# A change to a kernel

A Trainium2 kernel in raw Bass. Each change is traced through the code before it is run; then its result is given, and at the end why.

## The inputs

From the reference program:

~~~python
D_MODEL = 2048
BATCH = 1
SEQ = 256
DEPTH = 1
CHUNK = 64
EPS = 1e-6
GMLP_BLOCK = 128
GMLP_WIDTH = D_MODEL // 2
GMLP_GROUPS = 8
GMLP_GROUP_DIM = GMLP_WIDTH // GMLP_GROUPS
HEAD_DIM = 64
N_Q_HEADS = 16
N_KV_HEADS = 4
GQA_GROUP = N_Q_HEADS // N_KV_HEADS
WINDOW = 128
WINDOW_CHUNKS = WINDOW // CHUNK
Q_WIDTH = N_Q_HEADS * HEAD_DIM
KV_WIDTH = N_KV_HEADS * HEAD_DIM
N_BUCKETS = 32
MAX_DISTANCE = 128
D_FF = 4 * D_MODEL
CONV_WIDTH = 3
OFF_U = 0
OFF_V = OFF_U + GMLP_WIDTH
OFF_Q = OFF_V + GMLP_WIDTH
OFF_K = OFF_Q + Q_WIDTH
OFF_KV = OFF_K + KV_WIDTH
OFF_GA = OFF_KV + KV_WIDTH
OFF_GB = OFF_GA + D_MODEL
IN_COLS = OFF_GB + D_MODEL
kernel_name = "hybrid_gmlp_swa_sink_block"
_drawn_inputs = setup_inputs
def setup_inputs(seed: int = 0) -> dict:
    key = jax.random.key(seed)
    ks = jax.random.split(key, 20)
    f32 = jnp.float32
    nrm = lambda k, shp, sc: jax.random.normal(k, shp, f32) * sc
    return {
        "x": nrm(ks[0], (BATCH, SEQ, D_MODEL), 1.0),
        "ln_pre_mix": 1.0 + nrm(ks[1], (D_MODEL,), 0.05),
        "w_in": nrm(ks[2], (D_MODEL, IN_COLS), D_MODEL ** -0.5),
        "ln_v_g": 1.0 + nrm(ks[3], (GMLP_WIDTH,), 0.05),
        "ln_v_b": nrm(ks[4], (GMLP_WIDTH,), 0.02),
        "w_spatial": nrm(ks[5], (GMLP_GROUPS, GMLP_BLOCK, GMLP_BLOCK), GMLP_BLOCK ** -0.5),
        "b_spatial": 1.0 + nrm(ks[6], (GMLP_GROUPS, GMLP_BLOCK), 0.1),
        "rel_bias": nrm(ks[7], (N_BUCKETS, N_Q_HEADS), 0.2),
        "sinks": nrm(ks[8], (N_Q_HEADS,), 0.5),
        "w_a_out": nrm(ks[9], (GMLP_WIDTH, D_MODEL), GMLP_WIDTH ** -0.5),
        "w_b_out": nrm(ks[10], (Q_WIDTH, D_MODEL), Q_WIDTH ** -0.5),
        "w_o": nrm(ks[11], (D_MODEL, D_MODEL), D_MODEL ** -0.5),
        "ln_post_mix": 1.0 + nrm(ks[12], (D_MODEL,), 0.05),
        "ln_pre_ffn": 1.0 + nrm(ks[13], (D_MODEL,), 0.05),
        "w_up": nrm(ks[14], (D_MODEL, 2 * D_FF), D_MODEL ** -0.5),
        "conv_w": nrm(ks[15], (CONV_WIDTH, 2 * D_FF), CONV_WIDTH ** -0.5),
        "w_down": nrm(ks[16], (D_FF, D_MODEL), D_FF ** -0.5),
        "ln_post_ffn": 1.0 + nrm(ks[17], (D_MODEL,), 0.05),
    }
def setup_inputs(seed=0):
    import zlib
    import numpy as np
    out = dict(_drawn_inputs(seed))
    spreads = {}
    factors = {'ln_v_b': 5.617, 'sinks': 8.0}
    for name, (base, spread) in spreads.items():
        noise = np.random.default_rng([zlib.crc32(name.encode()), seed]).standard_normal(out[name].shape)
        drawn = base * np.exp(spread * noise) if base else spread * noise
        out[name] = __import__('jax').numpy.asarray(drawn.astype(out[name].dtype))
    for name, factor in factors.items():
        out[name] = (out[name] * factor).astype(out[name].dtype)
    return out
~~~

## The kernel

This version passes the check below. Parts that the changes do not touch are left out, as marked.

~~~python
import math
from contextlib import ExitStack
import concourse.bass as bass
from concourse import mybir
ALU = mybir.AluOpType
ACT = mybir.ActivationFunctionType
AX = mybir.AxisListType
F32 = mybir.dt.float32
F32R = mybir.dt.float32r
P = 128
S = 256
T = S // P
D = 2048
# ... lines 14 to 24 left out
FF = 4 * D
EPS = 1e-6
OFF_V = GW
OFF_Q = 2 * GW
OFF_GA = OFF_Q + QW + 2 * KVW
REL = 192
UNIT = 2048
HALF = UNIT // 2
RAW = 4
RING = 4
# ... lines 35 to 40 stand in the diff
N_GATE = N_U + 2 * 2 * GW // GC
N_Y = N_GATE + 2 * 2 * 2 * D // GC
N_WO = N_Y + 2 * 2 * D // GC
N_UP = N_WO + 2 * KD
N_DOWN = N_UP + 2 * 2 * 2 * FF // GC
N_END = N_DOWN + 2 * FF // P
G_QKV = 0
# ... lines 48 to 51 left out
G_END = G_UP + 2 * FF // GC
XPIECES = ((0, 1), (1, 2), (2, 3), (3, 4), (4, 8), (8, 16))
def block_program(nc, x, x_t, pre_gains, w_in, ln_v_g, ln_v_b, w_spatial, b_spatial, rel_bias, sinks, w_a_out, w_b_out,
                  w_o, ln_post_mix, w_up, conv_w, w_down, ln_post_ffn, bucket_onehot, out):
# ... lines 56 to 58 left out
    token_forms = nc.dram_tensor("token_forms", (STORED, P, 12 * P), F32, kind="Internal").ap()
# ... lines 60 to 62 left out
    with ExitStack() as ctx:
# ... lines 64 to 67 left out
        raw = sb("raw", [P, RAW, UNIT])
# ... lines 69 to 79 left out
        convw = sb("convw", [P, 3, 2 * FF // P])
# ... lines 81 to 87 left out
        arena = sb("arena", [P, 24640])
        def region(at, *shape):
            size = math.prod(shape)
            v = arena[:, at:at + size]
            names = "abc"[:len(shape)]
            if len(shape) > 1:
                v = v.rearrange(f"p ({' '.join(names)}) -> p {' '.join(names)}", **dict(zip(names, shape)))
            return v
# ... lines 96 to 122 left out
        junk_mix = region(13696, 2 * T, SW)
# ... lines 124 to 130 left out
        ffT = region(4096, FF // P, S)
# ... lines 132 to 136 left out
        yn = [region(20480, T, SW), region(4096, T, SW)]
        forms = actT[:].rearrange("p k a s -> p (k a s)")
        B1, B2, BT, BLK = 0, 512, 1536, 512
        b_hi, b_lo = forms[:, 0:7 * BLK], forms[:, 7 * BLK:14 * BLK]
        s_hi, s_lo = forms[:, 7168:7680], forms[:, 7680:8192]
        a_hi, a_lo = a_parts[:, 0, :], a_parts[:, 1, :]
        staged_forms = xs[:].rearrange("p r a s -> p (r a s)")
        st_x_hi, st_x_lo = (staged_forms[:, i * 512:(i + 1) * 512].rearrange("p (k s) -> p k s", k=2) for i in (0, 1))
# ... lines 145 to 150 stand in the diff
            return unit.sweep.src[:, unit.k:unit.k + 2, :].rearrange("p k s -> p (k s)")[:, P:4 * P]
        def part_of_actT(k):
            return actT[:, k:k + 2, :, :].rearrange("p k a s -> p (k a s)")
        EARLY = 2
        early_hi = [part_of_actT(8 + 4 * h) for h in range(EARLY)]
        early_lo = [part_of_actT(10 + 4 * h) for h in range(EARLY)]
        ps = ctx.enter_context(nc.psum_tensor("ps", [P, 8, 512], F32))
        raw_landed = [sem(f"raw_landed{i}") for i in range(RAW)]
# ... lines 159 to 165 left out
        small = {k: sem(f"{k}_landed") for k in ("relb", "onehot", "gains", "convw", "ws", "sink", "bsp",
                                                 "lnvg", "lnvb", "gain", "gain2")}
# ... lines 168 to 172 left out
        lo_ready = sem("lo_ready")
# ... lines 174 to 225 left out
        form_summed = sem("form_summed")
        form_hi = sem("form_hi")
# ... lines 228 to 245 left out
        WARM, WARM_OUT = 28, 29
        ROOT, RECIP = 32, 64
        MAX, TOP, SHIFT, SINKEXP, SUM, DEN, RDEN = range(7)
        ATT = (10, 9)
        SHIFTED = (6, 5)
        XC = 512
        WARM_PASSES = 9
        SUMS, HALVES_HI = 7, 5
        class Sweep:
            def __init__(self, index, start, units, sevens, src, sums, s123, s4, p_bank, behind=None):
                self.index, self.start, self.units, self.sevens = index, start, units, sevens
                self.src, self.sums, self.s123, self.s4, self.p_bank = src, sums, s123, s4, p_bank
                self.place = behind.place + 2 * (behind.units - len(behind.sevens)) if behind else 0
                self.ring_start = behind.ring_start if behind else start
                self.middle = range(sevens[0], sevens[-1] + 1)
                self.left = range(sevens[-1] + 1, units)
                self.done = (behind.done if behind else []) + [start + 2 * u + j + 1 for u in range(units)
# ... lines 263 to 272 stand in the diff
                self.sweep = sweep
                self.k = 2 * u
                self.before = sweep.start + 2 * u
                self.slot = u % RAW
                self.landed = 16 * (self.before // 2 // RAW + 1)
                sevens = [x for x in sweep.sevens if x < u]
                self.forms = FORMS[sweep.index] + len(sevens)
                self.place = sweep.place + 2 * (u - len(sevens))
                self.freed = sweep.start + 2 * (sevens[-1] + 1 if sevens else 0)
                self.seven = u in sweep.sevens
                self.first = u == sweep.sevens[0]
                self.last = u == sweep.sevens[-1]
                self.early_sums = self.first or self.seven and u - 2 not in sweep.sevens
            def free_at(self, j):
                place = self.place + j
                return self.sweep.done[place - RING] if place >= RING else self.sweep.ring_start + place - RING + 1
        WO_SUMS, WO_HALVES, DOWN_SUMS, DOWN_HI, DOWN_LO = SUMS * FORMS[1], HALVES_HI * FORMS[1], 3, 4, 3
# ... lines 290 to 303 stand in the diff
        YS = 3
        def head_at(i):
            return i // REP * REP + i % 2 * 2 + i % REP // 2
        def att_base(kv, n):
            return kv * sum(ATT) + n * ATT[0]
        block = ctx.enter_context(nc.Block())
        @block.sync
        def _(sp):
            def load(m, slot, src):
                if not (isinstance(m, int) and m == 0):
                    sp.wait_ge(lo_ready, 8 * m + (2 * slot - 6))
                dst = raw[:, slot, :].rearrange("p (k c) -> p k c", k=src.shape[1])
                sp.dma_start(dst, src).then_inc(raw_landed[slot], 16)
            def load_x(i):
                k0, k1 = XPIECES[i]
                sp.dma_start(xT[:, k0:k1, :], x_t[:, k0:k1, :]).then_inc(x_landed[i], 16)
            def units_a(m, w, c0, c1):
                for s in range(RAW):
                    load(m, s, w[:, s % 2 * 8:s % 2 * 8 + 8, bass.ds((c0, c1)[s // 2], GC)])
            def units_b(m, w, i, c0):
                for s in range(RAW):
                    load(m, s, w[:, bass.ds(8 * i + 2 * s, 2), c0:c0 + SW])
            load_x(0)
            for c in range(2):
                sp.dma_start(raw[:, 0, c * 512:(c + 1) * 512], w_in[:, 0, OFF_V + c * 512:OFF_V + (c + 1) * 512])\
                  .then_inc(first_half_landed[c], 16)
            load_x(1)
            for c, landed in enumerate((second_half_landed, raw_landed[0])):
                sp.dma_start(raw[:, 0, HALF + c * 512:HALF + (c + 1) * 512],
                             w_in[:, 1, OFF_V + c * 512:OFF_V + (c + 1) * 512]).then_inc(landed, 16)
            for k, landed in ((2, third_half_landed), (3, raw_landed[1])):
                load_x(k)
                sp.dma_start(raw[:, 1, k % 2 * HALF:(k % 2 + 1) * HALF], w_in[:, k, OFF_V:OFF_V + SW]).then_inc(landed, 16)
            load_x(4)
            for s in (2, 3):
                load(0, s, w_in[:, 2 * s:2 * s + 2, OFF_V:OFF_V + SW])
            load_x(5)
            for s in range(RAW):
                load(1, s, w_in[:, 8 + 2 * s:10 + 2 * s, OFF_V:OFF_V + SW])
                if s == 1:
                    sp.dma_start(xn, x.rearrange("(t p) d -> p t d", p=P)).then_inc(x_rows_landed, 16)
            sp.dma_start(relb[:], rel_bias).then_inc(small["relb"], 16)
            sp.dma_start(onehot[:], bucket_onehot).then_inc(small["onehot"], 16)
            sp.dma_start(sink_nat[:], sinks.partition_broadcast(P)).then_inc(small["sink"], 16)
            sp.dma_start(wsT, w_spatial).then_inc(small["ws"], 16)
            sp.dma_start(convw[:], conv_w).then_inc(small["convw"], 16)
            sp.dma_start(lnvg, ln_v_g.partition_broadcast(P)).then_inc(small["lnvg"], 16)
            sp.dma_start(lnvb, ln_v_b.partition_broadcast(P)).then_inc(small["lnvb"], 16)
            sp.dma_start(bsp, b_spatial.partition_broadcast(P)).then_inc(small["bsp"], 16)
            for base, turns, off in ((N_QKV // 8, (QW + 2 * KVW) // (2 * GC), OFF_Q),
                                     (N_U // 8, GW // (2 * GC), 0), (N_GATE // 8, 2 * D // (2 * GC), OFF_GA)):
                with sp.Fori(0, turns) as i:
                    units_a(i + base, w_in, i * (2 * GC) + off, i * (2 * GC) + (off + GC))
            with sp.Fori(0, D // (2 * GC)) as i:
                for s in range(RAW):
                    load(i + N_Y // 8, s, (w_a_out, w_b_out)[s % 2][:, :, bass.ds(i * (2 * GC) + s // 2 * GC, GC)])
            for sweep in range(2):
                for i in range(KD // 8):
                    units_b(N_WO // 8 + sweep * (KD // 8) + i, w_o, i, sweep * SW)
            for s in range(RAW):
                sp.wait_ge(lo_ready, N_UP + 2 * s - 6)
                both = w_up[:, 4 * s:4 * s + 4, :].rearrange("p k (g c) -> p g k c", g=2)[:, :, :, 0:GC]
                sp.dma_start(raw[:, s, :].rearrange("p (g k c) -> p g k c", g=2, k=4), both).then_inc(raw_landed[s], 16)
            def store_token_forms(u):
                sp.wait_ge(tokens_lo, u + 1)
                sp.dma_start(token_forms[bass.ds(u, 1), :, :].rearrange("o p c -> p (o c)"), staged_forms[:, 4 * P:16 * P].bitcast(F32))\
                  .then_inc(token_forms_stored, 16)
            for i in (1, 2):
                units_a(i + N_UP // 8, w_up, i * GC, i * GC + FF)
            with sp.Fori(3, FF // GC) as i:
                for s in range(RAW):
                    if s == 3:
                        store_token_forms(i - 3)
                    load(i + N_UP // 8, s, w_up[:, s % 2 * 8:s % 2 * 8 + 8, bass.ds(i * GC + s // 2 * FF, GC)])
            def load_token_forms(unit):
                parts = token_forms[unit.k // 2, :, :]
                if unit.seven:
                    if unit.part_landed > 16:
                        sp.wait_ge(half_used, unit.part_free)
                    sp.dma_start(s_parts[:, unit.part, :].bitcast(F32), parts[:, P:12 * P]).then_inc(s_parts_landed[unit.part], 16)
                else:
                    sp.wait_ge(half_used, unit.free_at(1))
                    sp.dma_start(xs[:, 2 * unit.pair:2 * unit.pair + 2, 1, :].bitcast(F32),
                                 parts[:, 0:4 * P].rearrange("p (k s) -> p k s", k=2)).then_inc(x_lo_landed[unit.pair], 16)
            for sweep in (down0, down1):
                for u in range(sweep.units):
                    unit = DownUnit(sweep, u)
                    sp.wait_ge(lo_ready, unit.before - 6)
                    sp.dma_start(raw[:, unit.slot, :].rearrange("p (k c) -> p k c", k=2),
                                 w_down[:, unit.k:unit.k + 2, (sweep.index - 1) * SW:sweep.index * SW])\
# ... lines 394 to 402 stand in the diff
                sp.wait_ge(fin, i + 1)
                sp.dma_start(out[t * P:(t + 1) * P, c0:c1], x1[:, t, c0:c1]).then_inc(out_stored, 16)
            sp.wait_ge(out_stored, 16 * len(pieces))
        @block.gpsimd
        def _(pool):
            pool.memset(stat[:, WARM:WARM + 1], 1.0).then_inc(warm_set, 1)
            pool.memset(ident[:], 0.0).then_inc(pool_done, 1)
# ... lines 410 to 417 left out
            pool.wait_ge(small["ws"], 16)
            pool.memset(wsT[CHUNK:P, :, 0:CHUNK], 0.0).then_inc(pool_done, 1)
        @block.scalar
        def _(act):
            def split(m, h, fresh=False, free=None):
# ... lines 423 to 426 left out
                if not fresh:
                    act.wait_ge(half_used, 8 * m + (h - RING + 1 if free is None else free))
                act.activation(w_hi[:, h % RING, :], raw[:, h // 2, h % 2 * HALF:(h % 2 + 1) * HALF], ACT.Copy)\
                   .then_inc(hi_ready, 1)
            def split_xs(m, h, src, free=None):
                act.wait_ge(half_used, 8 * m + (h - RING + 1 if free is None else free))
                act.activation(xs[:, h % RING, 0, :], src, ACT.Copy)
# ... lines 434 to 444 left out
            def split_rows(which, before, quarter):
                for k in range(4 * quarter, 4 * quarter + 4):
                    act.wait_ge(tr_done, before + k + 1)
# ... lines 448 to 452 left out
            def split_first_rows(which, before, t):
                tokens = slice(t * P, (t + 1) * P)
                for k in range(4):
                    act.wait_ge(tr_done, before + 4 * t + k + 1)
                    act.activation(actT[:, k, 0, tokens], ps[:, 4 + k, tokens], ACT.Copy, scale=gvec[:, which, k:k + 1])\
                       .then_inc(hi_split, 1)
            def square(src, junk, col, done_sem=None):
                act.activation(junk, src, ACT.Square, accum_out=stat[:, col:col + 1]).then_inc(sq_done, 1)
            def root(col, t, before):
                act.wait_ge(ms_done, before + t + 1)
# ... lines 463 to 466 left out
            act.dma_start(gvec[:], pre_gains).then_inc(small["gains"], 16)
# ... lines 468 to 476 left out
            act.wait_ge(small["gains"], 16)
# ... lines 478 to 480 left out
            for h, k in ((4, 4), (5, None), (6, 6), (7, None)):
                if k is not None:
# ... lines 483 to 485 left out
            for h, k in ((0, 8), (1, 10), (2, 12), (3, 14), (4, None), (5, None), (6, None), (7, None)):
                if k is not None:
# ... lines 488 to 546 left out
            act.wait_ge(small["sink"], 16)
# ... lines 548 to 635 left out
            def round_sums(unit):
                n = SUMS * unit.forms
                sums = unit.sweep.sums
                act.wait_ge(form_summed, n + 2)
                act.activation(b_hi[:, BT:BT + 2 * BLK], sums[:, 0, :], ACT.Copy).then_inc(form_hi, 1)
                act.wait_ge(form_summed, n + 6)
                act.activation(s_hi[:, 0:3 * P], unit.sweep.s123, ACT.Copy)
                act.activation(s_hi[:, 3 * P:4 * P], unit.sweep.s4, ACT.Copy).then_inc(form_hi, 1)
                act.wait_ge(form_summed, n + 7)
                act.activation(b_hi[:, BT + 2 * BLK:BT + 4 * BLK], sums[:, 1, :], ACT.Copy).then_inc(hi_ready, 2)
            def b_half(unit, j):
                slot = (unit.place + j) % RING
                act.wait_ge(half_used, unit.free_at(j))
                act.activation(xs[:, slot, 0, :], unit.sweep.src[:, unit.k + j, :], ACT.Copy)
                act.wait_ge(raw_landed[unit.slot], unit.landed)
                act.activation(w_hi[:, slot, :], raw[:, unit.slot, j * HALF:(j + 1) * HALF], ACT.Copy).then_inc(hi_ready, 1)
            def round_block_sums(unit):
                sums = unit.sweep.sums
                act.wait_ge(form_summed, unit.summed + 1)
                act.activation(b_hi[:, BT:BT + 2 * BLK], sums[:, 0, :], ACT.Copy).then_inc(form_hi, 1)
                act.wait_ge(form_summed, unit.summed + 3)
                act.activation(b_hi[:, BT + 2 * BLK:BT + 4 * BLK], sums[:, 1, :], ACT.Copy).then_inc(hi_ready, 2)
            def middle(sweep):
                for u in sweep.middle:
                    unit = Unit(sweep, u)
                    if unit.seven:
                        round_given(unit)
                        if sweep is wo_sweep:
                            round_sums(unit)
                        else:
                            round_block_sums(DownUnit(sweep, u))
# ... lines 667 to 669 left out
            def copy_p1(sweep):
                act.wait_ge(half_used, sweep.sevens_done)
                act.activation(sweep.sums[:, 1, 0:BLK], ps[:, sweep.p_bank, :], ACT.Copy).then_inc(u_copied, 1)
# ... lines 673 to 675 left out
            act.dma_start(gain, ln_post_mix.partition_broadcast(P)).then_inc(small["gain"], 16)
            for h in range(2 * WO_SEVENS[0]):
                b_half(Unit(wo_sweep, h // 2), h % 2)
# ... lines 679 to 684 left out
            for h in range(wo_sweep.left[0] * 2, KD):
                if h == KD - 1:
                    copy_p1(wo_sweep)
                b_half(Unit(wo_sweep, h // 2), h % 2)
# ... lines 689 to 708 left out
            square(ps[:, 3, :], junk_mix[:, T + 1, 512:SW], LAST_SQ[0])
# ... lines 710 to 732 left out
            def round_tokens(it, first):
# ... lines 734 to 736 left out
                act.activation(st_x_hi, ffT[:, bass.ds(2 * it - 4, 2), :], ACT.Copy).then_inc(tokens_hi, 1)
# ... lines 738 to 752 left out
            with act.Fori(3, FF // GC) as it:
                up_turn(it)
            def round_u():
                act.activation(ident_r, ident[:], ACT.Copy)
                act.wait_ge(u_summed, 12)
                for t in range(T):
# ... lines 759 to 765 stand in the diff
                    gelu_of(FF // GC - 1)
            act.wait_ge(ff_done, FF // GC)
            act.dma_start(gain2, ln_post_ffn.partition_broadcast(P)).then_inc(small["gain2"], 16)
            middle(down0)
            for h in range(down0.left[0] * 2, FF // P):
                if h == FF // P - 1:
# ... lines 772 to 778 stand in the diff
                        act.wait_ge(c_summed, T + t + 1)
                        square(yn[0][:, t, :], actT[:, 2 * t:2 * t + 2, :, :], SWEEP_FFN + t)
            act.wait_ge(sq_done, 6 * T + 1)
            middle(down1)
            for h in range(down1.left[0] * 2, FF // P):
                if h == FF // P - 2:
                    copy_p1(down1)
                b_half(Unit(down1, h // 2), h % 2)
                if h == FF // P - 2:
# ... lines 788 to 797 left out
        def _(dve):
            def split(m, h, shifted=True):
                dve.wait_ge(hi_ready, 8 * m + (h + 1))
                lo = w_lo_shifted[h % RING] if shifted else w_lo[:, h % RING, :]
                dve.tensor_tensor(lo, raw[:, h // 2, h % 2 * HALF:(h % 2 + 1) * HALF],
                                  w_hi[:, h % RING, :].bitcast(F32), ALU.subtract).then_inc(lo_ready, 1)
            def split_xs(m, h, src):
                dve.wait_ge(hi_ready, 8 * m + (h + 1))
                dve.tensor_tensor(xs[:, h % RING, 1, :], src, xs[:, h % RING, 0, :].bitcast(F32), ALU.subtract)
# ... lines 807 to 818 left out
            def recip(col, t, before):
                dve.wait_ge(rt_done, before + t + 1)
                dve.reciprocal(stat[:, RECIP + col + t:RECIP + col + t + 1], stat[:, ROOT + col + t:ROOT + col + t + 1])\
                   .then_inc(rs_done, 1)
                dve.wait_ge(rs_done, before + t + 1)
# ... lines 824 to 831 left out
            def split_rows(which, before, quarter):
                for k in range(4 * quarter, 4 * quarter + 4):
                    dve.wait_ge(hi_split, before + k + 1)
# ... lines 835 to 837 left out
            def split_early(m, h):
                dve.wait_ge(hi_ready, 8 * m + (h + 1))
                dve.tensor_tensor(early_lo[h], raw[:, h // 2, h % 2 * HALF:(h % 2 + 1) * HALF],
                                  early_hi[h].bitcast(F32), ALU.subtract).then_inc(lo_ready, 1)
            def split_first_rows(which, before, t):
                tokens = slice(t * P, (t + 1) * P)
                for k in range(4):
                    dve.wait_ge(hi_split, before + 4 * t + k + 1)
# ... lines 846 to 853 left out
            dve.wait_ge(small["gains"], 16)
# ... lines 855 to 865 left out
            for h, k in ((4, 4), (5, None), (6, 6), (7, None)):
                if k is not None:
# ... lines 868 to 870 left out
            for h, k in ((0, 8), (1, 10), (2, 12), (3, 14), (4, None), (5, None), (6, None), (7, None)):
                if k is not None:
# ... lines 873 to 883 left out
                if h == 6:
                    dve.wait_ge(small["relb"], 16)
# ... lines 886 to 919 left out
            for h in range(8):
# ... lines 921 to 923 left out
                if h == 4:
                    dve.wait_ge(small["lnvg"], 16)
# ... lines 926 to 930 left out
            for h in range(8):
# ... lines 932 to 939 left out
                if h == 5:
                    dve.wait_ge(small["lnvb"], 16)
# ... lines 942 to 950 left out
            def gate_turn(kv, n, first=False):
# ... lines 952 to 998 left out
                if first:
                    dve.wait_ge(small["bsp"], 16)
# ... lines 1001 to 1026 left out
            def y_turn(i, first=False):
                m = i + N_Y // 8
                g = 4 * i + G_Y
                for h in range(8):
                    if first and h in (1, 3):
                        for q in (h - 1, h):
                            dve.wait_ge(br_hi, q + 1)
                            src = uT[:, 4 * q:4 * q + 4, :] if q < 2 else qT[:, 4 * q - G8:4 * q - G8 + 4, :]
                            dve.tensor_tensor(actT[:, 4 * q:4 * q + 4, 1, :], src,
# ... lines 1036 to 1064 left out
            def sum_forms(unit, done):
# ... lines 1066 to 1069 left out
                t13, t2, t4 = two(sweep.sums[:, 0, :]), sweep.sums[:, 1, 0:BLK], sweep.sums[:, 1, BLK:2 * BLK]
                b21, b22 = block[:, 2 * BLK:3 * BLK], block[:, 3 * BLK:4 * BLK]
                a11, a21 = sweep.src[:, unit.k, P:S], sweep.src[:, unit.k, 0:P]
                a12, a22 = sweep.src[:, unit.k + 1, P:S], sweep.src[:, unit.k + 1, 0:P]
                s1, s2, s3 = (sweep.s123[:, q * P:(q + 1) * P] for q in range(3))
                dve.wait_ge(lo_ready, done)
# ... lines 1076 to 1078 left out
                dve.wait_ge(form_summed, n + 1)
                dve.tensor_tensor(s2, s1, a11, ALU.subtract).then_inc(form_summed, 1)
                dve.tensor_tensor(s3, a11, a21, ALU.subtract).then_inc(form_summed, 1)
                dve.wait_ge(form_summed, n + 2)
                dve.tensor_tensor(t2, b22, sweep.sums[:, 0, 0:BLK], ALU.subtract).then_inc(form_summed, 1)
                dve.wait_ge(form_summed, n + 3)
                dve.tensor_tensor(sweep.s4, a12, s2, ALU.subtract).then_inc(form_summed, 1)
                dve.wait_ge(form_summed, n + 5)
                dve.tensor_tensor(t4, b21, t2, ALU.subtract).then_inc(form_summed, 1)
            def sum_blocks(unit, done):
                sums = unit.sweep.sums
                block = raw[:, unit.slot, :]
                quarters = block.rearrange("p (a b c) -> p a b c", a=2, b=2)
                t2, t4 = sums[:, 1, 0:BLK], sums[:, 1, BLK:2 * BLK]
                b21, b22 = block[:, 2 * BLK:3 * BLK], block[:, 3 * BLK:4 * BLK]
                dve.wait_ge(lo_ready, done)
                dve.wait_ge(raw_landed[unit.slot], unit.landed)
                dve.tensor_tensor(two(sums[:, 0, :]), quarters[:, :, 1, :], quarters[:, 0, :, :], ALU.subtract)\
                   .then_inc(form_summed, 1)
                dve.wait_ge(form_summed, unit.summed + 1)
                dve.tensor_tensor(t2, b22, sums[:, 0, 0:BLK], ALU.subtract).then_inc(form_summed, 1)
                dve.wait_ge(form_summed, unit.summed + 2)
                dve.tensor_tensor(t4, b21, t2, ALU.subtract).then_inc(form_summed, 1)
# ... lines 1102 to 1111 left out
            def rest_of_sums(unit):
# ... lines 1113 to 1115 left out
                rest(b_lo[:, BT:BT + 2 * BLK], sweep.sums[:, 0, :], b_hi[:, BT:BT + 2 * BLK]).then_inc(form_lo, 1)
                dve.wait_ge(form_hi, n + 5)
                rest(s_lo[:, 0:3 * P], sweep.s123, s_hi[:, 0:3 * P])
                rest(s_lo[:, 3 * P:4 * P], sweep.s4, s_hi[:, 3 * P:4 * P]).then_inc(form_lo, 1)
                dve.wait_ge(hi_ready, unit.before + 2)
                rest(b_lo[:, BT + 2 * BLK:BT + 4 * BLK], sweep.sums[:, 1, :], b_hi[:, BT + 2 * BLK:BT + 4 * BLK])\
                    .then_inc(lo_ready, 2)
            def rest_of_given_blocks(unit):
                dve.wait_ge(form_hi, unit.hi + 1)
                rest(b_lo[:, B2:BT], raw[:, unit.slot, 2 * BLK:4 * BLK], b_hi[:, B2:BT]).then_inc(form_lo, 1)
                dve.wait_ge(form_hi, unit.hi + 2)
                rest(b_lo[:, B1:B2], raw[:, unit.slot, 0:BLK], b_hi[:, B1:B2]).then_inc(form_lo, 1)
            def rest_of_block_sums(unit):
                sums = unit.sweep.sums
                dve.wait_ge(form_hi, unit.hi + 4)
                rest(b_lo[:, BT:BT + 2 * BLK], sums[:, 0, :], b_hi[:, BT:BT + 2 * BLK]).then_inc(form_lo, 1)
                dve.wait_ge(hi_ready, unit.before + 2)
                rest(b_lo[:, BT + 2 * BLK:BT + 4 * BLK], sums[:, 1, :], b_hi[:, BT + 2 * BLK:BT + 4 * BLK])\
                    .then_inc(lo_ready, 2)
            def stored_unit(unit):
                for j in range(2):
                    slot = (unit.place + j) % RING
                    dve.wait_ge(hi_ready, unit.before + j + 1)
                    rest(w_lo[:, slot, :], raw[:, unit.slot, j * HALF:(j + 1) * HALF], w_hi[:, slot, :]).then_inc(lo_ready, 1)
            def down_middle(sweep):
                for u in sweep.middle:
                    unit = DownUnit(sweep, u)
                    if not unit.seven:
                        stored_unit(unit)
                    else:
                        if not unit.first:
                            sum_blocks(unit, unit.before)
                        rest_of_given_blocks(unit)
                        rest_of_block_sums(unit)
            def b_half(unit, j):
                slot = (unit.place + j) % RING
                dve.wait_ge(hi_ready, unit.before + j + 1)
                rest(xs[:, slot, 1, :], unit.sweep.src[:, unit.k + j, :], xs[:, slot, 0, :])
                rest(w_lo[:, slot, :], raw[:, unit.slot, j * HALF:(j + 1) * HALF], w_hi[:, slot, :]).then_inc(lo_ready, 1)
            def middle(sweep):
                for u in sweep.middle:
                    unit, after = Unit(sweep, u), Unit(sweep, u + 1)
                    if unit.seven:
                        if not unit.early_sums:
                            sum_forms(unit, unit.before)
                        rest_of_given(unit)
                        rest_of_sums(unit)
                    else:
                        if after.early_sums:
                            sum_forms(after, unit.before)
                        b_half(unit, 0)
                        b_half(unit, 1)
            def sum_products(sweep):
                u, n = sweep.sums, 4 * sweep.index
                p5, p6, p7 = (ps[:, sweep.p_bank + q, :] for q in (1, 2, 3))
                dve.wait_ge(u_copied, sweep.index + 1)
                dve.tensor_tensor(u[:, 1, BLK:SW], p6, u[:, 1, 0:BLK], ALU.add).then_inc(u_summed, 1)
                dve.wait_ge(u_summed, n + 1)
                dve.tensor_tensor(u[:, 0, 0:BLK], p7, u[:, 1, BLK:SW], ALU.add).then_inc(u_summed, 1)
                dve.tensor_tensor(u[:, 1, BLK:SW], p5, u[:, 1, BLK:SW], ALU.add).then_inc(u_summed, 1)
                dve.wait_ge(u_summed, n + 2)
                dve.tensor_tensor(u[:, 0, BLK:SW], p5, u[:, 0, 0:BLK], ALU.add).then_inc(u_summed, 1)
            def add_sums(sweep, used):
                dve.wait_ge(half_used, used)
                dve.wait_ge(u_summed, 4 * sweep.index + 4)
                for t in range(T):
                    part = two(sweep.sums[:, t, :])
                    dve.tensor_tensor(part, ps[:, 4 + 2 * t:6 + 2 * t, :], part, ALU.add).then_inc(c_summed, 1)
            for h in range(2 * WO_SEVENS[0]):
                unit = Unit(wo_sweep, h // 2)
                if h == 2 * WO_SEVENS[0] - 1:
                    sum_forms(Unit(wo_sweep, WO_SEVENS[0]), unit.before + 1)
# ... lines 1188 to 1194 left out
            for h in range(wo_sweep.left[0] * 2, KD):
                if h == KD - 1:
                    sum_products(wo_sweep)
                b_half(Unit(wo_sweep, h // 2), h % 2)
            for i in range(2):
                m = N_WO // 8 + 2 + i
                for h in range(8):
# ... lines 1202 to 1204 left out
                    if i == 0 and h == 5:
                        dve.wait_ge(small["gain"], 16)
                        for t in range(T):
                            dve.wait_ge(sq_done, 2 * T + t + 1)
                            dve.tensor_tensor(x1[:, t, 0:SW], wo_sums[:, t, :], gain[:, 0:SW], ALU.mult).then_inc(sw_out, 1)
            m = N_UP // 8
            def residual(piece, t, parts=1):
# ... lines 1212 to 1214 left out
                if piece == 0 or piece * XC >= SW:
                    dve.wait_ge(sw_out, (T + 1 + (piece * XC - SW) // XC * t + t if piece else t + 1))
# ... lines 1217 to 1222 left out
            def last_out(c, dst, gains, ready, count):
                cols = slice(c * (SW // 2), (c + 1) * (SW // 2))
# ... lines 1225 to 1243 left out
            sweep_out(0, 0, x1[:, 0, SW:D], gain[:, SW:D], sq_done, 3 * T + 1)
            residual(0, 0)
            first_columns_mean(SWEEP_MIX, 0, 4 * T, 2)
            last_out(0, x1[:, 1, SW:D], gain[:, SW:D], sq_done, 4 * T)
# ... lines 1248 to 1253 left out
            last_out(1, x1[:, 1, SW:D], gain[:, SW:D], sq_done, 4 * T + 1)
# ... lines 1255 to 1277 left out
            def conv(g, local, it, src, dst, tile0):
                done = CONV * local
                dve.wait_ge(summed, g + 1)
                dve.tensor_tensor(src[:, :, 2:], src[:, :, 2:], rrow[:].unsqueeze(1).broadcast_to([P, 2, S]), ALU.mult)\
# ... lines 1282 to 1285 left out
                for a in range(2):
                    dve.tensor_scalar(dst[:, a, :], src[:, a, 2:2 + S], w(2, a), None, ALU.mult).then_inc(conv_step, 1)
                for i in (1, 0):
                    for a in range(2):
                        dve.wait_ge(conv_step, done + (2 * (1 - i) + a + 1))
                        dve.scalar_tensor_tensor(out=dst[:, a, :], in0=src[:, a, i:i + S], scalar=w(i, a),
# ... lines 1292 to 1300 left out
            def first_gate_conv():
                dve.wait_ge(small["convw"], 16)
# ... lines 1303 to 1306 left out
            def value_half(it, first=False):
# ... lines 1308 to 1312 left out
                conv(g, 2 * it + 1, it, vsum, cval, FF // P)
            def product(it):
                dve.wait_ge(gelu_done, it + 1)
                dve.wait_ge(conv_step, 2 * CONV * it + 2 * CONV)
                dve.tensor_tensor(ffT[:, bass.ds(2 * it, 2), :], gelu, cval, ALU.mult).then_inc(ff_done, 1)
            def sum_tokens(it):
                at = 2 * it - 4
                def tokens(k, t):
                    return ffT[:, bass.ds(at + k, 1), t * P:(t + 1) * P]
                s1, s2, s3, s4 = (token_sums[:, q:q + 1, :] for q in range(4))
# ... lines 1323 to 1329 left out
                dve.tensor_tensor(s4, a12, s2, ALU.subtract).then_inc(tokens_summed, 1)
            def rest_of_tokens(it):
                dve.wait_ge(tokens_hi, 2 * it - 2)
                dve.tensor_tensor(st_x_lo, ffT[:, bass.ds(2 * it - 4, 2), :], st_x_hi.bitcast(F32), ALU.subtract)
# ... lines 1334 to 1348 left out
                        product(it - 1)
            gate_half(0, first=True)
            up_turn(1, second=True)
            with dve.Fori(2, FF // GC) as it:
                up_turn(it)
            def rest_of_u():
                for t in range(T):
# ... lines 1356 to 1365 stand in the diff
                    product(FF // GC - 1)
            dve.wait_ge(ff_done, FF // GC)
            down_middle(down0)
            for h in range(down0.left[0] * 2, FF // P):
                if h == FF // P - 1:
                    sum_products(down0)
                if h // 2 >= STORED:
# ... lines 1373 to 1384 stand in the diff
                    sum_products(down1)
                if h // 2 >= STORED:
                    b_half(Unit(down1, h // 2), h % 2)
                elif h % 2:
                    stored_unit(DownUnit(down1, h // 2))
                if h == FF // P - 2:
                    rest_of_u()
            dve.wait_ge(small["gain2"], 16)
            for t in range(T):
                dve.wait_ge(sq_done, 5 * T + t + 2)
                dve.tensor_tensor(yn[0][:, t, :], yn[0][:, t, :], gain2[:, 0:SW], ALU.mult).then_inc(sw_out, 1)
            def result(t, sweep, outs, c0=0, c1=SW):
                dve.wait_ge(sw_out, outs)
                part = x1[:, t, sweep * SW + c0:sweep * SW + c1]
                dve.scalar_tensor_tensor(out=part, in0=yn[sweep][:, t, c0:c1],
# ... lines 1400 to 1403 left out
            sweep_out(0, 0, yn[1][:, 0, :], gain2[:, SW:D], sq_done, 6 * T + 2)
# ... lines 1405 to 1408 left out
            last_out(0, yn[1][:, 1, :], gain2[:, SW:D], sq_done, 7 * T + 1)
            last_mean(FFN_OUT, 1, 7 * T + 2, 6)
            last_out(1, yn[1][:, 1, :], gain2[:, SW:D], sq_done, 7 * T + 2)
            recip(FFN_OUT, 1, 4 * T)
            result(1, 0, 2 * T + 3, 0, SW // 2)
            result(1, 0, 2 * T + 3, SW // 2, SW)
            result(1, 1, 4 * T + 1, 0, SW // 2)
            result(1, 1, 4 * T + 2, SW // 2, SW)
        @block.tensor
        def _(pe):
# ... lines 1419 to 1424 left out
            def half_a(m, h, k0, bank, rows_before):
# ... lines 1426 to 1433 left out
                pe.wait_ge(lo_ready, 8 * m + (h + 1))
# ... lines 1435 to 1452 left out
            def narrow_early(m, h, columns, bank):
                pe.wait_ge(lo_ready, 8 * m + (h + 1))
# ... lines 1455 to 1459 left out
            def pair_a(m, h0, k0, k_first, k_last, bank, lo_first=False, branch_lo=False, wide_next=False):
# ... lines 1461 to 1472 left out
                def run_lo(signal):
                    for h in (h0, h0 + 1):
                        pe.wait_ge(lo_ready, 8 * m + (h + 1))
# ... lines 1476 to 1492 left out
            def half_b(ready, slot, bank, first, last):
                x_hi, x_lo = xs[:, slot, 0, :], xs[:, slot, 1, :]
                pe.wait_ge(lo_ready, ready)
                for t in range(T):
                    tokens = slice(t * P, (t + 1) * P)
                    for xpart, wpart in ((x_hi, w_hi), (x_hi, w_lo), (x_lo, w_hi)):
                        for c in range(2):
                            ins = pe.matmul(ps[:, bank + 2 * t + c, :], xpart[:, tokens],
                                            wpart[:, slot, c * 512:(c + 1) * 512],
                                            start=(first and xpart is x_hi and wpart is w_hi),
                                            stop=(last and xpart is x_lo))
                ins.then_inc(half_used, 1)
            def last_halves(m, between=None, products=None):
# ... lines 1506 to 1513 left out
                for h in range(4, 8):
                    if products and h == 7:
                        products()
                    pe.wait_ge(lo_ready, 8 * m + (h + 1))
# ... lines 1518 to 1526 left out
            def half_v(k):
# ... lines 1528 to 1535 left out
                for xpart, wpart in ((x_hi, w_hi), (x_lo, w_hi), (x_hi, w_lo)):
                    if wpart is w_lo:
                        pe.wait_ge(lo_ready, k + 1)
                    elif k < 2 and xpart is x_lo:
                        pe.wait_ge(lo_split, k + 1)
                    for c in range(2):
                        if k < 2 and c == 1 and xpart is x_hi and wpart is w_hi:
                            pe.wait_ge(hi_ready, k + 1)
                        for t in range(T):
                            ins = pe.matmul(ps[:, 4 + 2 * t + c, :], xpart[:, t * P:(t + 1) * P],
                                            wpart[:, slot, c * 512:(c + 1) * 512],
                                            start=(k == 0 and xpart is x_hi and wpart is w_hi),
                                            stop=(k == KD - 1 and wpart is w_lo))
# ... lines 1549 to 1573 left out
            def bias_table():
                pe.wait_ge(z_gelu, T)
                pe.wait_ge(rb_perm, 1)
                pe.wait_ge(small["onehot"], 16)
# ... lines 1578 to 1645 left out
            def seven_products(unit):
                p_bank, c_bank = unit.sweep.p_bank, 4 - unit.sweep.p_bank
                down = unit.sweep is not wo_sweep
# ... lines 1649 to 1665 left out
                p1 = (a_given(0), b(B1), p_bank, True)
# ... lines 1667 to 1669 left out
                p5 = (a_sum(0), b(BT), p_bank + 1, True)
                p6 = (a_sum(1), b(BT + 2 * BLK), p_bank + 2, True)
                p7 = (a_sum(2), b(BT + BLK), p_bank + 3, True)
# ... lines 1673 to 1679 left out
                pe.wait_ge(lo_ready, unit.before + 2)
                together((p4, p6)).then_inc(half_used, 2)
            def ordinary(unit, j, first=False, last=False):
                if unit.sweep is not wo_sweep and unit.stored and j == 0:
                    pe.wait_ge(x_lo_landed[unit.pair], unit.x_lo_at)
                half_b(unit.before + j + 1, (unit.place + j) % RING, 4 - unit.sweep.p_bank, first, last)
            def middle(sweep):
                for u in sweep.middle:
                    unit = Unit(sweep, u) if sweep is wo_sweep else DownUnit(sweep, u)
# ... lines 1689 to 1693 left out
            for h in range(2 * WO_SEVENS[0]):
                ordinary(Unit(wo_sweep, h // 2), h % 2, first=h == 0)
            pe.wait_ge(summed, G_UP)
            middle(wo_sweep)
            for h in range(wo_sweep.left[0] * 2, KD):
                ordinary(Unit(wo_sweep, h // 2), h % 2, last=h == KD - 1)
# ... lines 1700 to 1731 left out
                    turn_rows(place // 2 + 1)
            spread_rrow(4, 2)
            with pe.Fori(1, FF // GC) as it:
                group_turn(it + N_UP // 8, 2 * it + G_UP)
            def add_products():
                pe.wait_ge(u_rest, T)
# ... lines 1738 to 1751 stand in the diff
            for h in range(down1.left[0] * 2, FF // P - 4):
                ordinary(DownUnit(down1, h // 2), h % 2)
            last_halves(N_END // 8 - 1, products=add_products)
_INS = ["x", "x_t", "pre_gains", "w_in", "ln_v_g", "ln_v_b", "w_spatial", "b_spatial", "rel_bias", "sinks", "w_a_out",
        "w_b_out", "w_o", "ln_post_mix", "w_up", "conv_w", "w_down", "ln_post_ffn"]
_OUTS = [((1, S, D), "float32")]
# ... lines 1758 to 1766 left out
def kernel(**inputs):
# ... lines 1768 to 1775 left out
    laid["conv_w"] = inputs["conv_w"].reshape(3, 2 * FF // P, P).transpose(2, 0, 1)
# ... lines 1777 to 1787 left out
    got = tuple(r.results[0][f"out_{i}_dram"] for i in range(len(_OUTS)))
    return got[0]
~~~

## The check

Each version is built for the chip and then run in the instruction-level simulator with its race detector on. The run must end, and the outputs must be finite and agree with the reference within bounds. A version can fail by a data race, a semaphore race, a deadlock, NaN or inf, wrong values, a read of memory that it has not written, or a refusal by the build. The simulator fills memory that was never written with NaN and refuses most reads of bytes that still belong to an earlier tile.

## Change 1, to the kernel above

~~~diff
--- before.py
+++ after.py
@@ -35,6 +35,7 @@
 GC = 256
 SW = 1024
 STORED = FF // GC - 2
+FIRST = 3
 N_VSG = 0
 N_QKV = N_VSG + KD
 N_U = N_QKV + 2 * 2 * (QW + 2 * KVW) // GC
@@ -145,6 +146,7 @@
         st_s_hi, st_s_lo = (staged_forms[:, i * 512:(i + 1) * 512].rearrange("p (q s) -> p q s", q=4) for i in (2, 3))
         u_hi, u_lo, ident_r = forms[:, 0:2048], forms[:, 2048:4096], forms[:, 4096:4096 + P]
         gain2 = region(22528, D)
+        sums1 = region(13696, T, SW)
         wo_sums = region(19840, T, SW)
         wo_s123, wo_s4 = region(23168, 3 * P), region(23552, P)
         def given(unit):
@@ -263,10 +265,10 @@
                                                                if u not in sevens for j in range(2)]
                 self.sevens_done = start + 2 * sevens[-1] + 2
         WO_SEVENS = (3, 5)
-        DOWN_SEVENS = [tuple(range(4, 30, 2))] * 2
+        DOWN_SEVENS = [tuple(range(FIRST, STORED, 2))] * 2
         wo_sweep = Sweep(0, N_WO, KD // 2, WO_SEVENS, gates, wo_sums, wo_s123, wo_s4, 0)
         down0 = Sweep(1, N_DOWN, FF // P // 2, DOWN_SEVENS[0], ffT, yn[0], None, None, 0)
-        down1 = Sweep(2, N_DOWN + FF // P, FF // P // 2, DOWN_SEVENS[1], ffT, yn[1], None, None, 4, behind=down0)
+        down1 = Sweep(2, N_DOWN + FF // P, FF // P // 2, DOWN_SEVENS[1], ffT, sums1, None, None, 4, behind=down0)
         FORMS = (0, len(WO_SEVENS), len(WO_SEVENS) + len(DOWN_SEVENS[0]))
         class Unit:
             def __init__(self, sweep, u):
@@ -290,14 +292,14 @@
         class DownUnit(Unit):
             def __init__(self, sweep, u):
                 super().__init__(sweep, u)
-                self.stored = RAW <= u < STORED
+                self.stored = FIRST <= u < STORED
                 n = self.forms - FORMS[1]
                 self.summed, self.hi, self.lo = WO_SUMS + DOWN_SUMS * n, WO_HALVES + DOWN_HI * n, WO_HALVES + DOWN_LO * n
                 self.part, self.part_landed = n % 2, 16 * (n // 2 + 1)
                 used = [w.start + 2 * v + 2 for w in (down0, down1) for v in w.sevens]
                 self.part_free = used[n - 2]
                 self.pair = self.place % RING // 2
-                before = [Unit(w, v) for w in (down0, down1)[:sweep.index] for v in range(RAW, STORED)
+                before = [Unit(w, v) for w in (down0, down1)[:sweep.index] for v in range(FIRST, STORED)
                           if v not in w.sevens and (w is not sweep or v < u)]
                 self.x_lo_at = 16 * (1 + sum(v.place % RING // 2 == self.pair for v in before))
         CONV = 6
@@ -394,9 +396,9 @@
                       .then_inc(raw_landed[unit.slot], 16)
                     if sweep is down0 and u == 2:
                         store_token_forms(STORED - 1)
-                    if sweep is down0 and u == RAW:
+                    if sweep is down0 and u == FIRST:
                         sp.wait_ge(token_forms_stored, 16 * STORED)
-                    if RAW <= u - 1 < STORED:
+                    if FIRST <= u - 1 < STORED:
                         load_token_forms(DownUnit(sweep, u - 1))
             pieces = [(0, 0, SW), (0, SW, D)] + [(1, c, c + SW // 2) for c in range(0, D, SW // 2)]
             for i, (t, c0, c1) in enumerate(pieces):
@@ -759,7 +761,7 @@
                     act.activation(u_hi[:, t * SW:(t + 1) * SW], yn[1][:, t, :], ACT.Copy).then_inc(u_rounded, 1)
             act.wait_ge(ff_done, 4)
             act.wait_ge(token_forms_stored, 16 * STORED)
-            for h in range(8):
+            for h in range(2 * FIRST):
                 b_half(Unit(down0, h // 2), h % 2)
                 if h == 3:
                     copy_out(G_END - 1, 2, N_DOWN)
@@ -772,7 +774,7 @@
                     copy_p1(down0)
                 b_half(Unit(down0, h // 2), h % 2)
             load_root_table(2)
-            for h in range(8):
+            for h in range(2 * FIRST):
                 b_half(Unit(down1, h // 2), h % 2)
                 if h == 3:
                     for t in range(T):
@@ -1356,10 +1358,10 @@
                     dve.wait_ge(u_rounded, t + 1)
                     dve.tensor_tensor(u_lo[:, t * SW:(t + 1) * SW], yn[1][:, t, :],
                                       u_hi[:, t * SW:(t + 1) * SW].bitcast(F32), ALU.subtract).then_inc(u_rest, 1)
-            for h in range(8):
+            for h in range(2 * FIRST):
                 unit = Unit(down0, h // 2)
-                if h == 7:
-                    sum_blocks(DownUnit(down0, RAW), unit.before + 1)
+                if h == 2 * FIRST - 1:
+                    sum_blocks(DownUnit(down0, FIRST), unit.before + 1)
                 b_half(unit, h % 2)
                 if h == 3:
                     value_half(FF // GC - 1)
@@ -1373,12 +1375,12 @@
                     b_half(Unit(down0, h // 2), h % 2)
                 elif h % 2:
                     stored_unit(DownUnit(down0, h // 2))
-            for h in range(8):
+            for h in range(2 * FIRST):
                 unit = Unit(down1, h // 2)
                 b_half(unit, h % 2)
                 if h == 3:
                     add_sums(down0, N_DOWN + FF // P)
-            sum_blocks(DownUnit(down1, RAW), unit.before + 2)
+            sum_blocks(DownUnit(down1, FIRST), unit.before + 2)
             down_middle(down1)
             for h in range(down1.left[0] * 2, FF // P):
                 if h == FF // P - 2:
@@ -1738,14 +1740,14 @@
                 for part in (u_hi, u_lo):
                     for bank in range(4):
                         pe.matmul(ps[:, bank, :], ident_r, part[:, bank * BLK:(bank + 1) * BLK], start=False, stop=False)
-            for h in range(8):
+            for h in range(2 * FIRST):
                 ordinary(DownUnit(down0, h // 2), h % 2, first=h == 0)
             pe.wait_ge(summed, G_END)
             middle(down0)
             for h in range(down0.left[0] * 2, FF // P):
                 ordinary(DownUnit(down0, h // 2), h % 2, last=h == FF // P - 1)
             pe.wait_ge(u_summed, 8)
-            for h in range(8):
+            for h in range(2 * FIRST):
                 ordinary(DownUnit(down1, h // 2), h % 2, first=h == 0)
             pe.wait_ge(c_summed, 2 * T)
             middle(down1)
~~~

### Trace

1. Hunks in order.
 - Adds `FIRST = 3`.
 - Adds `sums1 = region(13696, T, SW)` in the arena.
 - `DOWN_SEVENS` becomes `range(FIRST, STORED, 2)`; `down1.sums` goes from `yn[1]` to `sums1`.
 - `DownUnit.stored` and the `before` list start at `FIRST`.
 - The sync engine's wait on `token_forms_stored` and its first load of token forms move to `FIRST`.
 - ACT: both head loops go from 8 to 6 halves.
 - DVE: both head loops go to 6 halves, and `sum_blocks` for the first seven targets unit 3.
 - PE: both head loops go to 6 halves.

2. Constants. FF = 8192, so `FF // GC` = 32, STORED = 30, FF // P = 64 and there are 32 units. The old sevens were 4, 6, ..., 28 (13 of them). The new ones are 3, 5, ..., 29 (14). `middle` = 3..29, `left` = 30, 31. `FORMS` = (0, 2, 16).

3. Ring places. `down0` has 2*(32-14) = 36 ordinary halves, so `down1.place` = 36. Unit 30 of down1 sits at 36 + 2*(30-14) = 68, slot 0. PE's last loop is now `range(60, 60)`, empty, and `last_halves` takes halves 4..7 of the final group. ACT and DVE put those in slots 0..3, as they did before (old place 38 + 2*17 = 72, also slot 0). How `last_halves` names its slots is left out, but the mapping it sees is unchanged. `free_at` indexes `done[place-4]`, and the two sweeps' lists total 72 entries, so it stays in range.

4. Does shortening the heads to h = 0..5 drop work tied to a later h? In ACT the hunk ends at line 765 with `copy_out(G_END - 1, 2, N_DOWN)`, and line 766 is `gelu_of(FF // GC - 1)`, under the same `if h == 3`. In DVE, `value_half` is line 1365 and `product(FF // GC - 1)` is 1366, also under h == 3. `add_sums` and the squares hang on h == 3 too. Nothing is lost, so `ff_done` still reaches 32.

5. Down0's first seven. At h == 5, DVE waits `lo_ready` for `unit.before + 1` = N_DOWN + 5, which it has already signalled, and `raw_landed[3]`. It writes `yn[0]`, at 20480..22528, above ffT. The sync engine passes u = 2 (the last store), waits for `16 * STORED` at u = 3, and loads forms of unit 3 when u = 4. Every store is queued before that wait, so no cycle appears there.

6. Part buffers. For down1 unit 3, n = 14, so part 0 and `part_landed` = 16*8. `used[n-2]` is unit 27 of down0, the last user but one. For n = 27 the part is 1 and `used[25]` exists. The alternation holds.

7. Where is `sums1`? It spans 13696..15744. `ffT = region(4096, FF // P, S)` spans 4096 + 64*256 = 20480. Offset (13696-4096)/256 = 37.5, so `sums1` covers half of tile 37, tiles 38..44, and half of tile 45. Those belong to units 18..22. The old choice, `yn[1]` at 4096..6144, covered tiles 0..7, whose units 0..3 had been consumed by the head loop. With unit 3 now a seven, that reason for moving is real, but is the new place dead?

8. It is not. Ordinary stored units still take their high part from ffT: ACT's `b_half` runs `act.activation(xs[:, slot, 0, :], unit.sweep.src[:, unit.k + j, :], ACT.Copy)`, and the sync engine restores only plane 1 of `xs`. What DRAM holds is `staged_forms[:, 4 * P:16 * P]`: x_lo, s_hi and s_lo, without x_hi. Down1's `sum_blocks` for unit 3 writes sums into 13696..15744 before units 18..22 are read. Those activations are destroyed: finite, but wrong.

9. Is any overlap also unordered? At unit 18 (tiles 36, 37): DVE's `sum_blocks(19)` follows `stored_unit(18)`, which waits `hi_ready` for both halves. ACT raises that after reading tile 37, so this pair is ordered. For unit 20, ACT has already passed `act.wait_ge(form_summed, unit.summed + 3)` for unit 19, which orders its reads after DVE's writes. This pair closes too.

10. Unit 19 is a seven, with tiles 38 and 39 at 13824..14336. In ACT's `middle`, `round_given(unit)` runs before `round_block_sums`. Its body is left out. `given(unit)` returns `src[:, unit.k:unit.k + 2, :]` columns P to 4P, here 13952..14336, and DRAM has no high part of it, so ACT has to read ffT for it. DVE's `sum_blocks(unit, unit.before)` waits only on `lo_ready` through unit 18 and on `raw_landed`, then writes `two(sums[:, 0, :])`, 13696..14720. ACT's arrival at `form_summed` comes later, in `round_block_sums`. DVE's `form_hi` waits come later as well, in `rest_of_given_blocks`. No printed wait orders DVE's write against ACT's read of 13952..14336. The Trainium skill's overview says engines run in parallel and meet only through semaphores, and that unsynchronised access to the same memory is a hazard. This is a write against a read with nothing between.

11. Unit 21 repeats it: tiles 42 and 43 at 14848..15360 lie inside `sums[:, 1, :]`, where `t2` and `t4` are written by the same `sum_blocks`, while ACT's `round_given(21)` may be reading.

12. Consumers of the old name. `copy_p1(down1)` and `sum_products(down1)` now write `sums1`. ACT's `round_u` still reads `yn[1][:, t, :]`, and DVE's `rest_of_u` subtracts from `yn[1][:, t, :]`. Nothing printed writes `yn[1]` as sums any more, so it holds ffT tiles 0..7. These were written, so this is no uninitialised read. PE's `add_products` then adds stale activations through the identity into banks 0..3. The second half of the columns would be wrong on every schedule.

13. Later reuse of `yn[1]` by `sweep_out(0, 0, yn[1][:, 0, :], ...)` follows the `sq_done` waits. A further race there is not visible.

14. Ranking. Wrong values are certain from steps 8 and 12, but they show only when outputs are compared. The unordered DVE write against ACT's read of `given` at unit 19 is met earlier, during the run with the race detector on. It depends on the left-out body of `round_given` reading `given`, which the stored forms make necessary. The forecast is a data race first, with wrong values as the fallback if that read is ordered by an unseen line.

Verdict before the run: it fails with a data race (chance of passing: 2 in 100).

### Result

The version failed with a data race.

~~~text
RaceCondition: Single-core race (core 0)
READ(arena) without proper synchronization with prior op WRITE(arena) which is DVE instruction #1745, but this READ is only synchronized with DVE instructions through #1742.
Prior Instruction I-4250 : DVE TensorTensor wait:S[raw_landed3]>=1088 out=[dt.float32@arena_set+13696:[[24640, 128], [1, 1024]]] in=[dt.float32@raw_set+6656:[[8192, 128], [1024, 2], [1, 512]], dt.float32@raw_set+6144:[[8192, 128], [1, 1024]]] op=AluOpType.subtract  update:S[form_summed]++1
Current Instruction I-2199 : ACT Activation out=[dt.float32r@a_parts_set:[[768, 128], [1, 384]]] in=[dt.float32@arena_set+13952:[[24640, 128], [1, 384]], 0, 1, 0] func=ActivationFunctionType.Copy  update:S[form_hi]++1
~~~

## Trying a fix

Step 10 found it: `raw_landed3>=1088` is down1's unit 19, whose DVE write at 13696 meets ACT's 384-column read at 13952. Steps 8 and 12 add two value faults. Returning `sums1` to 4096 cures all three, but unit 3's given read must then precede the first sums.

~~~diff
--- before.py
+++ after.py
@@ -147,5 +147,5 @@
         u_hi, u_lo, ident_r = forms[:, 0:2048], forms[:, 2048:4096], forms[:, 4096:4096 + P]
         gain2 = region(22528, D)
-        sums1 = region(13696, T, SW)
+        sums1 = region(4096, T, SW)
         wo_sums = region(19840, T, SW)
         wo_s123, wo_s4 = region(23168, 3 * P), region(23552, P)
@@ -1381,4 +1381,5 @@
                 if h == 3:
                     add_sums(down0, N_DOWN + FF // P)
+            dve.wait_ge(form_hi, DownUnit(down1, FIRST).hi + 3)
             sum_blocks(DownUnit(down1, FIRST), unit.before + 2)
             down_middle(down1)
~~~

The sums cover tiles 0..7. Tiles 0..5 are spent once DVE has seen the head's `hi_ready` and, in `sum_blocks`, the `lo_ready` of its own head halves. Tiles 6 and 7 are read last by unit 3's given copy, likely the third `form_hi` count, since counts 1, 2 and 4 serve the blocks and first sums. `round_u` and `rest_of_u` again find the sums in `yn[1]`. The risk is a left-out wait in `round_given` that needs DVE's sums, which would deadlock, or a later fault hidden so far. Chance of passing: 87 in 100.

The patched version passed the check.

The run confirms that the patched version is free of the race and gives right values; it was not run on a chip. The patch cures the fault. The try says unit 3's given read "must then precede the first sums", but only `t4`, at 5632..6144, meets that read, so the wait orders two subtractions more than needed. The third `form_hi` count was inferred, as `round_given` is left out. Neither hunk was tested alone.

## Why change 1 failed

The rule that decides the case is in the Trainium skill's overview: engines meet only through semaphores, and unsynchronised access to the same memory is a hazard. A wait at unit 19 alone would order that pair but leave wrong values, because unit 3's sums have already overwritten those activations.

Before the change `yn[1]`, 4096..6144, covered tiles 0 to 7, which units 0 to 3 had used in the head before the first sums. A chip would give wrong values too: the code overwrites live data under any order.

The trace in hindsight. The forecast was right. Step 10 decided it, and its two ranges hold. It rested on the left-out body of `round_given`; the message settles that this range of ffT is read. Step 3 leaned on the left-out slots of `last_halves`, and step 8 on the left-out ACT dispatch to `b_half`.

The lost activations of step 8, the unit 21 race of step 11 and the stale `yn[1]` of step 12 were not run to a result. The patched version has none of them: `sums1` and `yn[1]` are the same bytes again, and those bytes lie below the tiles of units 18 to 22.

To carry over. When a scratch buffer moves inside a shared arena, map its range onto the tiles beneath and check that a semaphore orders the last read of each tile before the first write to the bytes which that read covers. Check also that every user of the old name follows the move.
